# A change to a kernel

A Trainium2 kernel in Tile. Each change is traced through the code before it is run; then its result is given, and at the end why.

## The inputs

From the reference program:

~~~python
D_MODEL = 1024
BATCH = 1
SEQ = 512
DEPTH = 2
CHUNK = 64
N_META = 16
Q_BLOCK = 128
PAD = Q_BLOCK - N_META
N_A_LAYERS = DEPTH // 2
N_B_LAYERS = DEPTH - N_A_LAYERS
RMS_EPS = 1e-6
GN_EPS = 1e-5
ROPE_THETA = 10000.0
MASK_VALUE = -1e30
RET_HEADS = 4
RET_QK_DIM = D_MODEL // RET_HEADS
RET_V_DIM = 2 * D_MODEL // RET_HEADS
RET_IN = 2 * RET_HEADS * RET_QK_DIM + 2 * RET_HEADS * RET_V_DIM
MLA_HEADS = 8
MLA_NOPE = 128
MLA_ROPE = 64
MLA_V = 128
MLA_Q_RANK = 768
MLA_KV_RANK = 512
FFN_HIDDEN = ((8 * D_MODEL + 3 * 256 - 1) // (3 * 256)) * 256
kernel_name = "yoco_retention_mla_meta_chunk_causal_trunk"
_drawn_inputs = setup_inputs
def setup_inputs(seed: int = 0) -> dict:
    key = jax.random.key(seed)
    ks = jax.random.split(key, 24)
    f32 = jnp.float32
    res = (2 * DEPTH) ** -0.5
    def w(k, shape, fan_in, scale=1.0):
        return jax.random.normal(k, shape, f32) * (fan_in ** -0.5) * scale
    def gain(k, shape):
        return 1.0 + 0.02 * jax.random.normal(k, shape, f32)
    return {
        "x": jax.random.normal(ks[0], (BATCH, SEQ, D_MODEL), f32),
        "meta": jax.random.normal(ks[1], (N_META, D_MODEL), f32),
        "norm_mix_g": gain(ks[2], (DEPTH, D_MODEL)),
        "norm_ffn_g": gain(ks[3], (DEPTH, D_MODEL)),
        "ret_w_in": w(ks[4], (N_A_LAYERS, D_MODEL, RET_IN), D_MODEL),
        "ret_gn_g": gain(ks[5], (N_A_LAYERS, RET_HEADS * RET_V_DIM)),
        "ret_w_o": w(ks[6], (N_A_LAYERS, RET_HEADS * RET_V_DIM, D_MODEL), RET_HEADS * RET_V_DIM, res),
        "mla_norm_kv_g": gain(ks[7], (D_MODEL,)),
        "mla_w_kv_a": w(ks[8], (D_MODEL, MLA_KV_RANK + MLA_ROPE), D_MODEL),
        "mla_kv_a_norm_g": gain(ks[9], (MLA_KV_RANK,)),
        "mla_w_kv_b": w(ks[10], (MLA_KV_RANK, MLA_HEADS * (MLA_NOPE + MLA_V)), MLA_KV_RANK),
        "mla_w_q_a": w(ks[11], (N_B_LAYERS, D_MODEL, MLA_Q_RANK), D_MODEL),
        "mla_q_a_norm_g": gain(ks[12], (N_B_LAYERS, MLA_Q_RANK)),
        "mla_w_q_b": w(ks[13], (N_B_LAYERS, MLA_Q_RANK, MLA_HEADS * (MLA_NOPE + MLA_ROPE)), MLA_Q_RANK),
        "mla_w_o": w(ks[14], (N_B_LAYERS, MLA_HEADS * MLA_V, D_MODEL), MLA_HEADS * MLA_V, res),
        "ffn_w1": w(ks[15], (DEPTH, D_MODEL, FFN_HIDDEN), D_MODEL),
        "ffn_w3": w(ks[16], (DEPTH, D_MODEL, FFN_HIDDEN), D_MODEL),
        "ffn_w2": w(ks[17], (DEPTH, FFN_HIDDEN, D_MODEL), FFN_HIDDEN, res),
        "final_g": gain(ks[18], (D_MODEL,)),
    }
def setup_inputs(seed=0):
    import zlib
    import numpy as np
    out = dict(_drawn_inputs(seed))
    spreads = {}
    factors = {'norm_mix_g': 4.311,
     'norm_ffn_g': 5.255,
     'ret_gn_g': 8.0,
     'mla_norm_kv_g': 8.0,
     'mla_kv_a_norm_g': 8.0,
     'mla_q_a_norm_g': 8.0,
     'final_g': 2.907}
    for name, (base, spread) in spreads.items():
        noise = np.random.default_rng([zlib.crc32(name.encode()), seed]).standard_normal(out[name].shape)
        drawn = base * np.exp(spread * noise) if base else spread * noise
        out[name] = __import__('jax').numpy.asarray(drawn.astype(out[name].dtype))
    for name, factor in factors.items():
        out[name] = (out[name] * factor).astype(out[name].dtype)
    return out
~~~

## The kernel

This version passes the check below. Parts that the changes do not touch are left out, as marked.

~~~python
from contextlib import ExitStack
from functools import partial
import numpy as np
import concourse.bacc as bacc
import concourse.bass as bass
import concourse.tile as tile
from concourse import mybir
from concourse.bass_utils import run_bass_kernel_spmd
F32 = mybir.dt.float32
F32R = mybir.dt.float32r
BF16 = mybir.dt.bfloat16
AF = mybir.ActivationFunctionType
ALU = mybir.AluOpType
AX = mybir.AxisListType
PSUM = bass.MemoryType.PSUM
P = 128
D = 1024
KD = D // P
SEQ = 512
META = 16
T = SEQ + META
HT = T // 2
CHUNK = 64
RH = 4
RDV = 512
MH = 8
NOPE = 128
ROPE = 64
QRANK = 768
KVRANK = 512
HID = 2816
KH = HID // P
XOFF = 144
TW = XOFF + SEQ
RMS_EPS = 1e-6
GN_EPS = 1e-5
MASK = -1e30
WC = 1024
SLOTS = 61
GAINS = {"mix0": (0, 8), "ffn0": (8, 8), "kv": (16, 8), "mix1": (24, 8), "ffn1": (32, 8),
         "final": (40, 8), "kva": (48, 4), "qa": (52, 6), "gn": (58, 16)}
NG = 74
def drain(steps):
    for _ in steps:
        pass
class Filler:
    def __init__(self, work):
        self.work = work
    def step(self):
        while self.work:
            first = next(iter(self.work))
            try:
                return next(self.work[first])
            except StopIteration:
                del self.work[first]
    def until(self, name):
        while name in self.work:
            first = next(iter(self.work))
            drain(self.work.pop(first))
class Head:
    def __init__(self, k, kn, v, vi, qn, qr, krh, krl):
        self.k, self.nc = k, k.nc
        self.kn, self.v, self.vi, self.qn, self.qr, self.krh, self.krl = kn, v, vi, qn, qr, krh, krl
        self.p = [None] * 4
    def scores(self, i):
        nc = self.nc
        scale = (NOPE + ROPE) ** -0.5
        kn, qn = self.kn, self.qn
        qs = slice(i * P, (i + 1) * P)
        nk = META + P * (i + 1)
        ps = self.k.ps()
        spans = [(0, max(nk, 256))] if nk <= 512 else [(0, HT), (HT, HT)]
        for b, (c0, w) in enumerate(spans):
            out = ps[:, b * 512 : b * 512 + w]
            cs = slice(c0, c0 + w)
            terms = [(qn[0], kn[0]), (qn[0], kn[1]), (qn[1], kn[0]), (self.qr, self.krh), (self.qr, self.krl)]
            m0 = nk - CHUNK - c0
            masked = 0 <= m0 < w
            for t, (x, y) in enumerate(terms):
                nc.tensor.matmul(out, x[:, qs], y[:, cs], start=t == 0, stop=t == 4 and not masked)
            if masked:
                nc.tensor.matmul(ps[:, b * 512 + m0 : b * 512 + m0 + CHUNK], self.k.ma, self.k.mb,
                                 start=False, stop=True)
        one = len(spans) == 1
        sv = ps[:, :nk] if one else self.k.halves(ps)
        p = self.p[i] = self.k.temp()
        pv = p[:, :nk] if one else self.k.two(p)
        mx = self.k.small.tile([P, 4], F32, tag="mx", name=self.k.name("mx"))
        nc.vector.tensor_reduce(out=mx[:, 0:1], in_=sv, op=ALU.max, axis=AX.X if one else AX.XY)
        nc.vector.tensor_scalar(out=mx[:, 1:2], in0=mx[:, 0:1], scalar1=-scale, scalar2=None, op0=ALU.mult)
        nc.scalar.activation(out=pv, in_=sv, func=AF.Exp, scale=scale, bias=mx[:, 1:2], accum_out=mx[:, 2:3])
        nc.vector.reciprocal(out=mx[:, 3:4], in_=mx[:, 2:3])
        nc.vector.tensor_scalar(out=p[:, :nk], in0=p[:, :nk], scalar1=mx[:, 3:4], scalar2=None, op0=ALU.mult)
    def weights(self, i):
        k, nc, p = self.k, self.nc, self.p[i]
        qs = slice(i * P, (i + 1) * P)
        if i == 0:
            self.ph = k.tp.tile([P, 4, SEQ], F32R, tag="pth", name=k.name("pth"), bufs=1)
            self.pl = k.tp.tile([P, 4, SEQ], F32R, tag="ptl", name=k.name("ptl"), bufs=1)
            self.mh, self.ml = (z[:META, 2:4, 0:256] for z in (self.ph, self.pl))
            for z in (self.ph, self.pl):
                nc.vector.memset(z.bitcast(F32)[:, 3, 256:384], 0.0)
        pt = k.ps()
        for j in range(i + 1):
            nc.tensor.transpose(pt[:, j * P : (j + 1) * P], p[:, META + j * P : META + (j + 1) * P], k.ident)
        nc.tensor.transpose(pt[:META, 512 : 512 + P], p[:, :META], k.ident)
        ptv = pt[:, : (i + 1) * P].rearrange("p (j q) -> p j q", q=P)
        k.split(self.ph[:, : i + 1, qs], self.pl[:, : i + 1, qs], ptv)
        qm = slice(i % 2 * P, i % 2 * P + P)
        k.split(self.mh[:, i // 2, qm], self.ml[:, i // 2, qm], pt[:META, 512 : 512 + P])
    def values(self):
        k, nc = self.k, self.nc
        po = k.ps()
        for j in range(5):
            vh, vl = (u[:, self.vi * P : (self.vi + 1) * P] for u in self.v[j])
            if j < 4:
                q0 = min(j, 2) * P
                parts = [(po[:, q0:SEQ], self.ph[:, j, q0:], self.pl[:, j, q0:])]
            else:
                parts = [(po[:, c * 256 : (c + 1) * 256], self.mh[:, c], self.ml[:, c]) for c in range(2)]
            for c, (out, ph, pl) in enumerate(parts):
                for t, (x, y) in enumerate(((vh, ph), (vh, pl), (vl, ph))):
                    nc.tensor.matmul(out, x, y, start=j == 0 and t == 0, stop=j == 4 and c == 1 and t == 2)
        hi, lo = k.slot(F32R), k.slot(F32R)
        k.split(hi[:, :SEQ], lo[:, :SEQ], po[:, :SEQ])
        return hi, lo
class Kernel:
    def __init__(self, ctx, tc, a):
        self.tc, self.nc, self.a = tc, tc.nc, a
        nc = self.nc
        self.cp = ctx.enter_context(tc.tile_pool(name="const", bufs=1))
        self.wp = ctx.enter_context(tc.tile_pool(name="wts", bufs=3))
        self.sp = ctx.enter_context(tc.tile_pool(name="acts", bufs=SLOTS))
        self.tp = ctx.enter_context(tc.tile_pool(name="temps", bufs=4))
        self.small = ctx.enter_context(tc.tile_pool(name="small", bufs=6))
        self.pp = ctx.enter_context(tc.tile_pool(name="psum", bufs=4, space=PSUM))
        self.n = 0
    def name(self, s):
        self.n += 1
        return f"{s}_{self.n}"
    def slot(self, dtype=F32):
        return self.sp.tile([P, T], dtype, tag="slot", name=self.name("s"))
    def temp(self):
        return self.tp.tile([P, T], F32, tag="tmp", name=self.name("t"))
    def ps(self):
        return self.pp.tile([P, 1024], F32, tag="ps", name=self.name("ps"))
    def const(self, shape, dtype=F32, name=None, src=None, eng=None):
        t = self.cp.tile(shape, dtype, tag=name, name=name)
        if src is not None:
            (eng or self.nc.gpsimd).dma_start(out=t, in_=src)
        return t
    @staticmethod
    def halves(ps):
        return ps.rearrange("p (h c) -> p h c", h=2)[:, :, :HT]
    @staticmethod
    def two(x):
        return x.rearrange("p (h c) -> p h c", h=2)
    def view(self, ps, full):
        return self.halves(ps) if full else ps[:, :SEQ]
    def cols(self, x, full):
        return self.two(x[:, :T]) if full else x[:, :SEQ]
    def tt(self, out, a, b, op):
        self.nc.vector.tensor_tensor(out=out, in0=a, in1=b, op=op)
    def split(self, hi, lo, src):
        self.nc.scalar.copy(out=hi, in_=src)
        self.tt(lo, src, hi.bitcast(F32), ALU.subtract)
    def split_scaled(self, hi, lo, src, scale):
        self.nc.scalar.activation(out=hi, in_=src, func=AF.Copy, scale=scale)
        self.nc.vector.scalar_tensor_tensor(
            out=lo, in0=src, scalar=scale, in1=hi.bitcast(F32), op0=ALU.mult, op1=ALU.subtract)
    def weight_tiles(self):
        return (self.wp.tile([P, WC], F32, tag="raw", name=self.name("raw")),
                self.wp.tile([P, WC], F32R, tag="whi", name=self.name("whi")),
                self.wp.tile([P, WC], F32R, tag="wlo", name=self.name("wlo")))
    def weights(self, src, n=WC):
        raw, hi, lo = self.weight_tiles()
        self.nc.sync.dma_start(out=raw[:, :n], in_=src)
        self.split(hi[:, :n], lo[:, :n], raw[:, :n])
        return hi, lo
    def mm(self, ps, w, x, first, last, full):
        mm = self.nc.tensor.matmul
        for i, (p, q) in enumerate(((0, 0), (0, 1), (1, 0))):
            s, e = first and i == 0, last and i == 2
            if full:
                for h in range(2):
                    mm(ps[:, h * 512 : h * 512 + HT], w[p], x[q][:, h * HT : (h + 1) * HT], start=s, stop=e)
            else:
                mm(ps[:, :SEQ], w[p], x[q], start=s, stop=e)
    def gemm(self, src, m0, nm, x, full, chunk_k=8, evac=None, mid=None):
        nk = len(x)
        for m in range(m0, m0 + nm):
# ... lines 192 to 202 left out
    def pair(self, x, full):
        n = T if full else SEQ
        return x[0][:, :n], x[1][:, :n]
    def square_add(self, acc, x, first):
        if first:
            self.nc.scalar.activation(out=acc, in_=x, func=AF.Square)
        else:
            t = self.temp()
            tv = t[:, : acc.shape[-1]]
            self.nc.scalar.activation(out=tv, in_=x, func=AF.Square)
            self.tt(acc, acc, tv, ALU.add)
    def colsum(self, acc, full):
        ps = self.ps()
        if full:
            for h in range(2):
                self.nc.tensor.matmul(ps[:, h * 512 : h * 512 + HT], self.ones, acc[:, h * HT : (h + 1) * HT],
                                      start=True, stop=True)
        else:
            self.nc.tensor.matmul(ps[:, :SEQ], self.ones, acc[:, :SEQ], start=True, stop=True)
        return ps
    def rstd(self, r, acc, n, eps, full):
        ps = self.colsum(acc, full)
        rv = self.cols(r, full)
        self.nc.scalar.activation(out=rv, in_=self.view(ps, full), func=AF.Sqrt, scale=1.0 / n, bias=eps)
        w = T if full else SEQ
        self.nc.vector.reciprocal(out=r[:, :w], in_=r[:, :w])
    def g(self, name, i):
        o = GAINS[name][0] + i
        return self.gains[:, o : o + 1]
    def run(self):
        nc, a = self.nc, self.a
        self.h = [self.const([P, T], name=f"h{k}") for k in range(KD)]
        self.gains = self.const([P, P], name="gains", src=a["gains"], eng=nc.sync)
        self.ones = self.const([P, P], name="ones")
        nc.vector.memset(self.ones, 1.0)
        self.eps_rms = self.const([P, 1], name="eps_rms")
        nc.vector.memset(self.eps_rms, RMS_EPS)
        self.eps_gn = self.const([P, 1], name="eps_gn")
        nc.vector.memset(self.eps_gn, GN_EPS)
        self.retention()
        self.ffn(0, True, self.prep_mla)
        self.mla()
        self.ffn(1, False, None)
    def prep(self, k, name, acc, full):
        v = self.h[k] if full else self.h[k][:, META:]
        n = T if full else SEQ
        hi, lo = self.slot(F32R), self.slot(F32R)
        self.split_scaled(hi[:, :n], lo[:, :n], v, self.g(name, k))
        if acc is not None:
            self.square_add(acc[:, :n], v, k == 0)
        return hi, lo
    def prep_ffn(self, layer, k):
        if k == 0:
            self.acc, self.x = self.slot(), []
        self.x.append(self.prep(k, f"ffn{layer}", self.acc, layer == 0))
    def prep_mla(self, k):
        if k == 0:
            self.acc, self.x, self.xq = self.slot(), [], []
        self.x.append(self.prep(k, "kv", self.acc, True))
        self.xq.append(self.prep(k, "mix1", None, False))
    def retention(self):
        nc, a = self.nc, self.a
        src = (a["w_k"][0], a["w_k"][1], a["w_q"][0])
# ... lines 266 to 298 left out
        self.xm = self.meta_tiles(x, "xm")
        r = self.slot()
        self.rstd(r, acc, D, self.eps_rms[:, 0:1], True)
        rc = self.const([P, 5], name="rc")
# ... lines 303 to 306 left out
        nc.vector.memset(rc, 1.0)
        for lo, hi, n in ((0, 4, P), (4, 5, META)):
            nc.vector.tensor_scalar(out=rc[:n, lo:hi], in0=pc[:n, lo:hi], scalar1=1.0 / D, scalar2=RMS_EPS,
                                    op0=ALU.mult, op1=ALU.add)
        nc.vector.reciprocal(out=rc, in_=rc)
        cr, sr = self.slot(), self.slot()
        self.tt(cr, ct, r, ALU.mult)
        self.tt(sr, st, r, ALU.mult)
        project = None
        for hd in range(RH):
            dec = self.tp.tile([P, TW], F32, tag="pth", name=self.name("dec"), bufs=1)
            nc.gpsimd.dma_start(out=dec, in_=a["decay"][hd])
            decm = self.tp.tile([META, T], F32, tag="ptl", name=self.name("decm"), bufs=1)
            nc.gpsimd.dma_start(out=decm, in_=a["decay_meta"][hd])
            if hd:
                pk, pq = [], []
                drain(self.gemm(a["w_k"], 2 * hd, 2, x, True, evac=lambda m, ps: pk.append(ps)))
                next(project)
                k = self.rotate(pk, ct, st)
                drain(project)
                drain(self.gemm(a["w_q"], 2 * hd, 2, x, True, evac=lambda m, ps: pq.append(ps)))
                values = self.ret_values(hd, x)
                next(values)
            q = self.rotate(pq, cr, sr)
            v = next(values)
            sc = self.ret_scores(q, k, dec, decm, rc)
            drain(values)
            o = self.ret_out(sc, v)
            gate = []
            def silu_gate(m, ps):
                t = self.temp()
                self.tt(self.two(t), self.halves(ps), self.two(r), ALU.mult)
                s = self.slot()
                nc.scalar.activation(out=s, in_=t, func=AF.Silu)
                gate.append(s)
            gates = self.gemm(a["w_g"], 4 * hd, 4, x, True, evac=silu_gate)
            y = []
            for _ in self.group_norm(hd, o, gate, y):
                next(gates, None)
            drain(gates)
            project = self.ret_project(hd, y)
        drain(project)
    def rotate(self, got, c, s):
        p1, p2 = (self.halves(p) for p in got)
        out = []
        for (u, cu), (w, cw), op in (((p1, c), (p2, s), ALU.subtract), ((p1, s), (p2, c), ALU.add)):
            m1, m2 = self.temp(), self.temp()
            self.tt(self.two(m1), u, self.two(cu), ALU.mult)
            self.tt(self.two(m2), w, self.two(cw), ALU.mult)
            self.tt(m1, m1, m2, op)
            hi, lo = self.slot(F32R), self.slot(F32R)
            self.split(hi, lo, m1)
            out.append((hi, lo))
        return out
    def meta_tiles(self, x, name):
        t = self.const([P, len(x), 48], F32R, name=name)
        self.nc.vector.memset(t.bitcast(F32), 0.0)
        for k, z in enumerate(x):
            for i in range(2):
                self.nc.scalar.copy(out=t[:, k, 32 * i : 32 * i + META], in_=z[i].bitcast(F32)[:, :META])
        return t
    def token_rows(self, x, xm, w, j, hi, lo):
        mm = self.nc.tensor.matmul
        ps = self.ps()
        last = len(x) - 1
        if j < 4:
            c = slice(META + P * j, META + P * (j + 1))
            for k in range(last + 1):
                for i, (p, q) in enumerate(((0, 0), (0, 1), (1, 0))):
                    mm(ps[:, :256], x[k][p][:, c], w[k][q], start=k == 0 and i == 0, stop=k == last and i == 2)
            self.split(hi, lo, ps[:, :256])
            return
        for k in range(last + 1):
            for i in (1, 0) if k else (0, 1):
                if i == 0:
                    mm(ps[:48, :256], xm[:, k], w[k][0], start=k == 0, stop=k == last)
                else:
                    mm(ps[:META, :256], xm[:, k, :META], w[k][1], start=False, stop=False)
        t = self.temp()[:META, :256]
        self.nc.scalar.copy(out=t, in_=ps[32:48, :256])
        self.tt(t, ps[:META, :256], t, ALU.add)
        self.split(hi, lo, t)
    def ret_values(self, hd, x):
        v = [(self.slot(F32R), self.slot(F32R)) for _ in range(5)]
        for c in range(2):
            src = self.a["w_v"][2 * hd + c]
            w = [self.weights(src[:, i * WC : (i + 1) * WC]) for i in range(2)]
            w = [[u[:, (k % 4) * 256 : (k % 4 + 1) * 256] for u in w[k // 4]] for k in range(KD)]
            if c == 0:
                yield
            for j in range(5):
                n = P if j < 4 else META
                self.token_rows(x, self.xm, w, j, *(z[:n, c * 256 : (c + 1) * 256] for z in v[j]))
            yield v
    def ret_scores(self, q, k, dec, decm, rc):
        nc = self.nc
        out = []
        for j in range(5):
            t0, n = (META + P * j, P) if j < 4 else (0, META)
            hs = (0, 1) if j in (0, 1, 4) else (1,)
            ps = self.ps()
            for half in hs:
                i = 0
                for d in range(2):
                    for p, s in ((0, 0), (0, 1), (1, 0)):
                        nc.tensor.matmul(ps[:n, half * 512 : half * 512 + HT], k[d][p][:, t0 : t0 + n],
                                         q[d][s][:, half * HT : (half + 1) * HT], start=i == 0, stop=i == 5)
                        i += 1
            c0 = hs[0] * HT
            w = T - c0
            d0 = c0 + P - P * j
            table = decm if j == 4 else dec[:, d0 : d0 + w]
            t = self.temp()
            if len(hs) == 2:
                pv, tv, dv = self.halves(ps)[:n], self.two(t)[:n], self.two(table)
            else:
                pv, tv, dv = ps[:n, 512 : 512 + HT], t[:n, :w], table
            nc.vector.scalar_tensor_tensor(out=tv, in0=pv, scalar=rc[:n, j : j + 1], in1=dv,
                                           op0=ALU.mult, op1=ALU.mult)
            if j == 3:
                hi, lo = out[2][0], out[2][1]
                off = HT
            else:
                hi, lo = self.slot(F32R), self.slot(F32R)
                off = 0
            self.split(hi[:n, off : off + w], lo[:n, off : off + w], t[:n, :w])
            out.append((hi, lo, off, hs, n))
        return out
    def ret_out(self, sc, v):
        o = []
        for vt in range(4):
            ps = self.ps()
            for half in range(2):
                js = [j for j in range(5) if half in sc[j][3]]
                for j in js:
                    hi, lo, off, hs, n = sc[j]
                    c0 = off + (half * HT if len(hs) == 2 else 0)
                    for i, (p, s) in enumerate(((0, hi), (0, lo), (1, hi))):
                        self.nc.tensor.matmul(ps[:, half * 512 : half * 512 + HT],
                                              v[j][p][:n, vt * P : (vt + 1) * P], s[:n, c0 : c0 + HT],
                                              start=j == js[0] and i == 0, stop=j == js[-1] and i == 2)
            t = self.slot()
            self.nc.scalar.copy(out=self.two(t), in_=self.halves(ps))
            o.append(t)
        return o
    def group_norm(self, hd, o, gate, y):
        nc = self.nc
        s = self.temp()
        self.tt(s, o[0], o[1], ALU.add)
        self.tt(s, s, o[2], ALU.add)
        self.tt(s, s, o[3], ALU.add)
        yield
        mu = self.halves(self.colsum(s, True))
        sq = self.temp()
        for vt in range(4):
            ov = self.two(o[vt])
            nc.vector.scalar_tensor_tensor(out=ov, in0=mu, scalar=-1.0 / RDV, in1=ov, op0=ALU.mult, op1=ALU.add)
            self.square_add(sq, o[vt], vt == 0)
        yield
        rs = self.temp()
        self.rstd(rs, sq, RDV, self.eps_gn[:, 0:1], True)
        for vt in range(4):
            while len(gate) <= vt:
                yield
            nc.vector.scalar_tensor_tensor(out=o[vt], in0=o[vt], scalar=self.g("gn", 4 * hd + vt), in1=rs,
                                           op0=ALU.mult, op1=ALU.mult)
            self.tt(o[vt], o[vt], gate[vt], ALU.mult)
            hi, lo = self.slot(F32R), self.slot(F32R)
            self.split(hi, lo, o[vt])
            y.append((hi, lo))
    def ret_project(self, hd, y):
        for mp in range(KD // 2):
            hi, lo = self.weights(self.a["w_ro"][hd, mp])
# ... lines 480 to 497 left out
        got = []
# ... lines 499 to 512 left out
        def add(m, ps):
            hv = self.two(self.h[m]) if full else self.h[m][:, META:]
            self.tt(hv, self.view(ps, full), hv, ALU.add)
            if part:
                prep(m)
# ... lines 518 to 526 left out
    def mla(self):
# ... lines 528 to 532 left out
        qtr = [self.slot(), self.slot()]
# ... lines 534 to 544 left out
        def evac_kv(m, ps):
            t = self.slot()
            self.tt(self.two(t), self.halves(ps), self.two(r), ALU.mult)
            craw.append(t)
            if m < 4:
                self.square_add(kacc, t, m == 0)
        def evac_q(m, ps):
            z = self.slot()
            self.tt(z[:, :SEQ], ps[:, :SEQ], r[:, META:], ALU.mult)
            qraw.append(z)
            self.square_add(qacc[:, :SEQ], z[:, :SEQ], m == 0)
        drain(self.gemm(a["w_kva"], 0, 5, xkv, True, evac=evac_kv,
                        mid=partial(self.rstd, r, acc, D, self.eps_rms[:, 0:1], True)))
        ckv, cq = [], []
# ... lines 559 to 568 left out
        krh, krl = self.slot(F32R), self.slot(F32R)
# ... lines 570 to 572 left out
        for _ in steps:
            next(norm, None)
        drain(norm)
        self.cm = self.meta_tiles(ckv, "cm")
        kv = [None] * (MH // 2)
        qn = [None] * MH
        qrope, att = [None, None], []
        def keys_values(pr):
            kn = []
            whi, wlo = self.weights(a["w_kbk"][pr])
            for i in range(2):
                ps = self.ps()
                for k in range(4):
                    c = slice((i * 4 + k) * P, (i * 4 + k + 1) * P)
                    self.mm(ps, (whi[:, c], wlo[:, c]), ckv[k], k == 0, k == 3, True)
                hi, lo = self.slot(F32R), self.slot(F32R)
                self.split(self.two(hi), self.two(lo), self.halves(ps))
                kn.append((hi, lo))
                yield
            v = []
            kv[pr] = kn, v
            yield from self.mla_values(pr, ckv, v)
        def query(n):
            def evac(m, ps):
                hi, lo = self.slot(F32R), self.slot(F32R)
                self.split(hi[:, :SEQ], lo[:, :SEQ], ps[:, :SEQ])
                qn[n] = hi, lo
            yield from self.gemm(a["w_qbn"], n, 1, cq, False, evac=evac)
        def rotary(g):
            got = []
            steps = self.gemm(a["w_qbr"], 2 * g, 2, cq, False, evac=lambda m, ps: got.append(ps[:, :SEQ]))
            yield next(steps)
            next(steps)
            qrope[g] = [self.slot(F32R) for _ in range(4)]
            yield from self.rotate_queries(got, qtr, qrope[g], urgent=g == 0)
        def project(pairs, g):
            w = [self.weights(a["w_mo"][pr, g]) for pr in pairs]
            for m in range(4 * g, 4 * g + 4):
                ps = self.ps()
                for i, pr in enumerate(pairs):
                    for k in range(2):
                        c = slice((m % 4 * 2 + k) * P, (m % 4 * 2 + k + 1) * P)
                        self.mm(ps, (w[i][0][:, c], w[i][1][:, c]), self.pair(att[2 * pr + k], False),
                                i == 0 and k == 0, i == len(pairs) - 1 and k == 1, False)
                hv = self.h[m][:, META:]
                self.tt(hv, ps[:, :SEQ], hv, ALU.add)
                if MH // 2 - 1 in pairs:
                    self.prep_ffn(1, m)
                yield
        first, second = keys_values(0), keys_values(1)
        next(first)
        norm = self.normed(qraw, qacc, "qa", QRANK, False, cq)
        next(norm)
        drain(first)
        for i, _ in enumerate(norm):
            if i % 2:
                next(second)
# ... lines 630 to 636 left out
        filler = Filler(order)
        prev = None
        for n in range(MH):
            pr, i = divmod(n, 2)
            filler.until(f"q{n}")
            kn, v = kv[pr]
            cur = Head(self, kn[i], v, i, qn[n], qrope[n // 4][n % 4], krh, krl)
            cur.scores(0)
            filler.step()
            if prev:
                prev.weights(3)
            filler.step()
            cur.scores(1)
            filler.step()
            if prev:
                att.append(prev.values())
            cur.scores(2)
            cur.weights(0)
            filler.step()
            cur.scores(3)
            cur.weights(1)
            filler.step()
            cur.weights(2)
            prev = cur
        prev.weights(3)
        filler.step()
        att.append(prev.values())
        filler.until("p2")
        drain(project([3], 0))
        drain(project([2, 3], 1))
    def normed(self, raw, acc, name, n, full, out):
        w = T if full else SEQ
        r = self.slot()
        self.rstd(r, acc, n, self.eps_rms[:, 0:1], full)
        yield
        for k, z in enumerate(raw):
            self.nc.vector.scalar_tensor_tensor(out=z[:, :w], in0=z[:, :w], scalar=self.g(name, k), in1=r[:, :w],
                                                op0=ALU.mult, op1=ALU.mult)
            hi, lo = self.slot(F32R), self.slot(F32R)
            self.split(hi[:, :w], lo[:, :w], z[:, :w])
            out.append((hi, lo))
            yield
    def mla_values(self, pr, ckv, out):
        w = self.weights(self.a["w_kbv"][pr])
        w = [[u[:, k * 256 : (k + 1) * 256] for u in w] for k in range(4)]
        v = [(self.slot(F32R), self.slot(F32R)) for _ in range(2)]
        vm = self.slot(F32R)
        for j in range(5):
            if j < 4:
                c = (j % 2) * 256
                out.append([u[:, c : c + 256] for u in v[j // 2]])
            else:
                out.append((vm[:META, :256], vm[:META, 256:512]))
            self.token_rows(ckv, self.cm, w, j, *out[j])
            yield
    def rotate_queries(self, got, tr, heads, urgent):
        p1, p2 = got
        c, s = (z[:, :SEQ] for z in tr)
        parts = []
        for u, w, op in ((c, s, ALU.subtract), (s, c, ALU.add)):
            m1, m2 = self.slot()[:, :SEQ], self.slot()[:, :SEQ]
            self.tt(m1, p1, u, ALU.mult)
            self.tt(m2, p2, w, ALU.mult)
            parts.append((m1, m2, op))
        for half, (m1, m2, op) in enumerate(parts):
            self.tt(m1, m1, m2, op)
            hi, lo = (self.slot(F32R)[:, :SEQ] for _ in range(2))
            self.split(hi, lo, m1)
            for j in range(4):
                to, of = half * 32, slice(32 * j, 32 * j + 32)
                if urgent:
                    self.nc.scalar.copy(out=heads[j][to : to + 32, :SEQ], in_=m1[of])
                else:
                    self.nc.gpsimd.dma_start(out=heads[j][to : to + 32, :SEQ], in_=hi[of])
                self.nc.gpsimd.dma_start(out=heads[j][64 + to : 96 + to, :SEQ], in_=lo[of])
            if half == 0:
                yield
    def finish(self, src, x):
        nc = self.nc
        n = SEQ // 2
        acc, r = self.slot(), self.slot()
        kept = {}
        def norm(half):
            tok = slice(half * n, (half + 1) * n)
            frames = slice(META + half * n, META + (half + 1) * n)
            ps = self.ps()
            nc.tensor.matmul(ps[:, :n], self.ones, acc[:, tok], start=True, stop=True)
            nc.scalar.activation(out=r[:, tok], in_=ps[:, :n], func=AF.Sqrt, scale=1.0 / D, bias=self.eps_rms[:, 0:1])
            nc.vector.reciprocal(out=r[:, tok], in_=r[:, tok])
            for k in range(KD):
                hv = self.h[k][:, frames]
                nc.vector.scalar_tensor_tensor(out=hv, in0=hv, scalar=self.g("final", k), in1=r[:, tok],
                                               op0=ALU.mult, op1=ALU.mult)
                nc.sync.dma_start(out=self.a["outT"][:, k, tok], in_=hv)
        for half in range(2):
            tok = slice(half * n, (half + 1) * n)
            frames = slice(META + half * n, META + (half + 1) * n)
            for m in range(KD):
                w = kept.get(m)
                if w is None:
                    w = []
                    for k0, k1 in ((0, 8), (8, KH // 2)):
                        raw, hi, lo = self.weight_tiles()
                        nc.sync.dma_start(out=raw[:, : (k1 - k0) * P], in_=src[m][:, k0 * P : k1 * P])
                        for k in range(k0, k1, 4):
                            c = slice((k - k0) * P, (min(k + 4, k1) - k0) * P)
                            if m > 1:
                                z = [self.slot(F32R)[:, : c.stop - c.start] for _ in range(2)]
                            else:
                                z = hi[:, c], lo[:, c]
                            self.split(z[0], z[1], raw[:, c])
                            w.append(z)
                    if m > 1:
                        kept[m] = w
                ps = self.ps()
                for k in range(len(x)):
                    hi, lo = (z[:, k % 4 * P : (k % 4 + 1) * P] for z in w[k // 4])
                    xh, xl = (z[:, tok] for z in x[k])
                    for i, (p, q) in enumerate(((hi, xh), (hi, xl), (lo, xh))):
                        nc.tensor.matmul(ps[:, :n], p, q, start=k == 0 and i == 0, stop=k == len(x) - 1 and i == 2)
                if half and m == 1:
                    norm(0)
                hv = self.h[m][:, frames]
                self.tt(hv, ps[:, :n], hv, ALU.add)
                self.square_add(acc[:, tok], hv, m == 0)
        norm(1)
def _blocks(w, cols=P):
    k, m = w.shape
    return np.ascontiguousarray(
        w.reshape(k // P, P, m // cols, cols).transpose(2, 1, 0, 3)).reshape(m // cols, P, k // P * cols)
def _angles(dim):
    inv = np.float32(1.0) / (np.float32(10000.0) ** (np.arange(0, dim, 2, dtype=np.float32) / np.float32(dim)))
    ang = np.arange(T, dtype=np.float32)[None, :] * inv.astype(np.float32)[:, None]
    return np.cos(ang).astype(np.float32), np.sin(ang).astype(np.float32)
def _constants():
    c, s = _angles(256)
# ... lines 773 to 775 left out
    qtrig = np.stack([np.tile(c[:, META:], (4, 1)), np.tile(s[:, META:], (4, 1))], 1)
# ... lines 777 to 782 left out
    mm = np.arange(META)[:, None]
# ... lines 784 to 815 left out
    qr = qb[:, :, NOPE:].reshape(QRANK, 2, 4, 2, 32).transpose(0, 1, 3, 2, 4)
# ... lines 817 to 820 left out
def kernel(**inputs):
    arrays = _arrays(inputs)
    nc = bacc.Bacc("TRN2", target_bir_lowering=False, num_devices=1)
    a = {k: nc.dram_tensor(k, v.shape, mybir.dt.from_np(v.dtype), kind="ExternalInput").ap()
         for k, v in arrays.items()}
    a["outT"] = nc.dram_tensor("outT", (P, KD, SEQ), F32, kind="ExternalOutput").ap()
    with tile.TileContext(nc) as tc:
        with ExitStack() as ctx:
            Kernel(ctx, tc, a).run()
    r = run_bass_kernel_spmd(nc, [arrays], core_ids=[0])
    out = np.asarray(r.results[0]["outT"]).transpose(1, 0, 2).reshape(D, SEQ)
    return np.ascontiguousarray(out.T)[None]
~~~

## The check

Each version is built for the chip and then run in the instruction-level simulator with its race detector on. The run must end, and the outputs must be finite and agree with the reference within bounds. A version can fail by a data race, a semaphore race, a deadlock, NaN or inf, wrong values, a read of memory that it has not written, or a refusal by the build. The simulator fills memory that was never written with NaN and refuses most reads of bytes that still belong to an earlier tile. Tile gives a tile its slot at its first write; tiles of one tag take their slots in the order in which the code first writes them, while other ready work may be reordered; a deadlock over slots is found when the kernel is built. The race detector takes semaphore waits and drains, with what follows from them, as order. Queue order serves between TensorE's matmuls and transposes, except in the row-tile case below; on another engine it does not order a compute instruction's write after an earlier compute instruction's read, whatever the distance. It also counts as data races, when nothing orders them, two engines on one PSUM bank and 32-partition quadrant, reads included; two matmuls from different row tiles of one tiling mode into one bank and quadrant; and two Pool instructions in which different Q7 cores both read or both write the same 16 partitions, the cores being counted from each operand's start partition. A wait on an engine's compute instruction covers its earlier compute instructions. Most reads of SBUF or PSUM bytes last written under another tensor's name are refused, padding included.

## Change 1, to the kernel above

~~~diff
--- before.py
+++ after.py
@@ -36,7 +36,7 @@
 GN_EPS = 1e-5
 MASK = -1e30
 WC = 1024
-SLOTS = 61
+SLOTS = 57
 GAINS = {"mix0": (0, 8), "ffn0": (8, 8), "kv": (16, 8), "mix1": (24, 8), "ffn1": (32, 8),
          "final": (40, 8), "kva": (48, 4), "qa": (52, 6), "gn": (58, 16)}
 NG = 74
@@ -58,10 +58,11 @@
             first = next(iter(self.work))
             drain(self.work.pop(first))
 class Head:
-    def __init__(self, k, kn, v, vi, qn, qr, krh, krl):
+    def __init__(self, k, n, kn, v, vi, qn, qr, krh, krl):
         self.k, self.nc = k, k.nc
         self.kn, self.v, self.vi, self.qn, self.qr, self.krh, self.krl = kn, v, vi, qn, qr, krh, krl
         self.p = [None] * 4
+        self.pm = k.meta_p[n % 2]
     def scores(self, i):
         nc = self.nc
         scale = (NOPE + ROPE) ** -0.5
@@ -97,7 +98,6 @@
         if i == 0:
             self.ph = k.tp.tile([P, 4, SEQ], F32R, tag="pth", name=k.name("pth"), bufs=1)
             self.pl = k.tp.tile([P, 4, SEQ], F32R, tag="ptl", name=k.name("ptl"), bufs=1)
-            self.mh, self.ml = (z[:META, 2:4, 0:256] for z in (self.ph, self.pl))
             for z in (self.ph, self.pl):
                 nc.vector.memset(z.bitcast(F32)[:, 3, 256:384], 0.0)
         pt = k.ps()
@@ -106,21 +106,18 @@
         nc.tensor.transpose(pt[:META, 512 : 512 + P], p[:, :META], k.ident)
         ptv = pt[:, : (i + 1) * P].rearrange("p (j q) -> p j q", q=P)
         k.split(self.ph[:, : i + 1, qs], self.pl[:, : i + 1, qs], ptv)
-        qm = slice(i % 2 * P, i % 2 * P + P)
-        k.split(self.mh[:, i // 2, qm], self.ml[:, i // 2, qm], pt[:META, 512 : 512 + P])
+        k.stacked(self.pm[:, qs], pt[:META, 512 : 512 + P], 64)
     def values(self):
         k, nc = self.k, self.nc
         po = k.ps()
-        for j in range(5):
-            vh, vl = (u[:, self.vi * P : (self.vi + 1) * P] for u in self.v[j])
-            if j < 4:
-                q0 = min(j, 2) * P
-                parts = [(po[:, q0:SEQ], self.ph[:, j, q0:], self.pl[:, j, q0:])]
-            else:
-                parts = [(po[:, c * 256 : (c + 1) * 256], self.mh[:, c], self.ml[:, c]) for c in range(2)]
-            for c, (out, ph, pl) in enumerate(parts):
-                for t, (x, y) in enumerate(((vh, ph), (vh, pl), (vl, ph))):
-                    nc.tensor.matmul(out, x, y, start=j == 0 and t == 0, stop=j == 4 and c == 1 and t == 2)
+        c = slice(self.vi * P, (self.vi + 1) * P)
+        for j in range(4):
+            vh, vl = (u[:, c] for u in self.v[j])
+            q0 = min(j, 2) * P
+            ph, pl = self.ph[:, j, q0:], self.pl[:, j, q0:]
+            for t, (x, y) in enumerate(((vh, ph), (vh, pl), (vl, ph))):
+                nc.tensor.matmul(po[:, q0:SEQ], x, y, start=j == 0 and t == 0, stop=False)
+        nc.tensor.matmul(po[:, :SEQ], self.v[4][:, c], self.pm[:, :SEQ], start=False, stop=True)
         hi, lo = k.slot(F32R), k.slot(F32R)
         k.split(hi[:, :SEQ], lo[:, :SEQ], po[:, :SEQ])
         return hi, lo
@@ -164,6 +161,11 @@
     def split(self, hi, lo, src):
         self.nc.scalar.copy(out=hi, in_=src)
         self.tt(lo, src, hi.bitcast(F32), ALU.subtract)
+    def stacked(self, dst, src, lo_at):
+        hi_at = 96 - lo_at
+        self.nc.scalar.copy(out=dst[:META], in_=src)
+        self.tt(dst[lo_at : lo_at + META], src, dst[:META].bitcast(F32), ALU.subtract)
+        self.nc.scalar.copy(out=dst[hi_at : hi_at + META], in_=src)
     def split_scaled(self, hi, lo, src, scale):
         self.nc.scalar.activation(out=hi, in_=src, func=AF.Copy, scale=scale)
         self.nc.vector.scalar_tensor_tensor(
@@ -235,6 +237,10 @@
         self.gains = self.const([P, P], name="gains", src=a["gains"], eng=nc.sync)
         self.ones = self.const([P, P], name="ones")
         nc.vector.memset(self.ones, 1.0)
+        self.meta_v = [self.const([80, RDV], F32R, name=f"meta_v{i}") for i in range(2)]
+        self.meta_p = [self.const([80, T], F32R, name=f"meta_p{i}") for i in range(2)]
+        for z in self.meta_v + self.meta_p:
+            nc.gpsimd.memset(z.bitcast(F32), 0.0)
         self.eps_rms = self.const([P, 1], name="eps_rms")
         nc.vector.memset(self.eps_rms, RMS_EPS)
         self.eps_gn = self.const([P, 1], name="eps_gn")
@@ -329,7 +335,7 @@
                 next(values)
             q = self.rotate(pq, cr, sr)
             v = next(values)
-            sc = self.ret_scores(q, k, dec, decm, rc)
+            sc = self.ret_scores(q, k, dec, decm, rc, self.meta_p[hd % 2])
             drain(values)
             o = self.ret_out(sc, v)
             gate = []
@@ -365,7 +371,7 @@
             for i in range(2):
                 self.nc.scalar.copy(out=t[:, k, 32 * i : 32 * i + META], in_=z[i].bitcast(F32)[:, :META])
         return t
-    def token_rows(self, x, xm, w, j, hi, lo):
+    def token_rows(self, x, xm, w, j, out):
         mm = self.nc.tensor.matmul
         ps = self.ps()
         last = len(x) - 1
@@ -374,7 +380,7 @@
             for k in range(last + 1):
                 for i, (p, q) in enumerate(((0, 0), (0, 1), (1, 0))):
                     mm(ps[:, :256], x[k][p][:, c], w[k][q], start=k == 0 and i == 0, stop=k == last and i == 2)
-            self.split(hi, lo, ps[:, :256])
+            self.split(*out, ps[:, :256])
             return
         for k in range(last + 1):
             for i in (1, 0) if k else (0, 1):
@@ -385,9 +391,10 @@
         t = self.temp()[:META, :256]
         self.nc.scalar.copy(out=t, in_=ps[32:48, :256])
         self.tt(t, ps[:META, :256], t, ALU.add)
-        self.split(hi, lo, t)
+        self.stacked(out, t, 32)
     def ret_values(self, hd, x):
-        v = [(self.slot(F32R), self.slot(F32R)) for _ in range(5)]
+        v = [(self.slot(F32R), self.slot(F32R)) for _ in range(4)]
+        vm = self.meta_v[hd % 2]
         for c in range(2):
             src = self.a["w_v"][2 * hd + c]
             w = [self.weights(src[:, i * WC : (i + 1) * WC]) for i in range(2)]
@@ -395,10 +402,10 @@
             if c == 0:
                 yield
             for j in range(5):
-                n = P if j < 4 else META
-                self.token_rows(x, self.xm, w, j, *(z[:n, c * 256 : (c + 1) * 256] for z in v[j]))
-            yield v
-    def ret_scores(self, q, k, dec, decm, rc):
+                cs = slice(c * 256, (c + 1) * 256)
+                self.token_rows(x, self.xm, w, j, [z[:, cs] for z in v[j]] if j < 4 else vm[:, cs])
+            yield v, vm
+    def ret_scores(self, q, k, dec, decm, rc, sm):
         nc = self.nc
         out = []
         for j in range(5):
@@ -423,28 +430,35 @@
                 pv, tv, dv = ps[:n, 512 : 512 + HT], t[:n, :w], table
             nc.vector.scalar_tensor_tensor(out=tv, in0=pv, scalar=rc[:n, j : j + 1], in1=dv,
                                            op0=ALU.mult, op1=ALU.mult)
+            if j == 4:
+                self.stacked(sm, t[:META], 64)
+                continue
+            off = 0
             if j == 3:
                 hi, lo = out[2][0], out[2][1]
                 off = HT
             else:
                 hi, lo = self.slot(F32R), self.slot(F32R)
-                off = 0
-            self.split(hi[:n, off : off + w], lo[:n, off : off + w], t[:n, :w])
-            out.append((hi, lo, off, hs, n))
-        return out
+            self.split(hi[:, off : off + w], lo[:, off : off + w], t[:, :w])
+            out.append((hi, lo, off, hs))
+        return out, sm
     def ret_out(self, sc, v):
+        mm = self.nc.tensor.matmul
+        (sc, sm), (v, vm) = sc, v
         o = []
         for vt in range(4):
             ps = self.ps()
+            c = slice(vt * P, (vt + 1) * P)
             for half in range(2):
-                js = [j for j in range(5) if half in sc[j][3]]
-                for j in js:
-                    hi, lo, off, hs, n = sc[j]
+                out = ps[:, half * 512 : half * 512 + HT]
+                for j in range(4):
+                    hi, lo, off, hs = sc[j]
+                    if half not in hs:
+                        continue
                     c0 = off + (half * HT if len(hs) == 2 else 0)
                     for i, (p, s) in enumerate(((0, hi), (0, lo), (1, hi))):
-                        self.nc.tensor.matmul(ps[:, half * 512 : half * 512 + HT],
-                                              v[j][p][:n, vt * P : (vt + 1) * P], s[:n, c0 : c0 + HT],
-                                              start=j == js[0] and i == 0, stop=j == js[-1] and i == 2)
+                        mm(out, v[j][p][:, c], s[:, c0 : c0 + HT], start=j == 0 and i == 0, stop=False)
+                mm(out, vm[:, c], sm[:, half * HT : (half + 1) * HT], start=False, stop=True)
             t = self.slot()
             self.nc.scalar.copy(out=self.two(t), in_=self.halves(ps))
             o.append(t)
@@ -640,7 +654,7 @@
             pr, i = divmod(n, 2)
             filler.until(f"q{n}")
             kn, v = kv[pr]
-            cur = Head(self, kn[i], v, i, qn[n], qrope[n // 4][n % 4], krh, krl)
+            cur = Head(self, n, kn[i], v, i, qn[n], qrope[n // 4][n % 4], krh, krl)
             cur.scores(0)
             filler.step()
             if prev:
@@ -680,14 +694,13 @@
         w = self.weights(self.a["w_kbv"][pr])
         w = [[u[:, k * 256 : (k + 1) * 256] for u in w] for k in range(4)]
         v = [(self.slot(F32R), self.slot(F32R)) for _ in range(2)]
-        vm = self.slot(F32R)
         for j in range(5):
             if j < 4:
                 c = (j % 2) * 256
                 out.append([u[:, c : c + 256] for u in v[j // 2]])
             else:
-                out.append((vm[:META, :256], vm[:META, 256:512]))
-            self.token_rows(ckv, self.cm, w, j, *out[j])
+                out.append(self.meta_v[pr % 2][:, :256])
+            self.token_rows(ckv, self.cm, w, j, out[j])
             yield
     def rotate_queries(self, got, tr, heads, urgent):
         p1, p2 = got
~~~

### Trace

1. Hunks in order.
- `SLOTS` goes from 61 to 57: tag `slot`, pool `acts`.
- `Head.__init__` takes `n` and picks `k.meta_p[n % 2]`.
- `Head.weights` drops `mh`/`ml` (columns of `ph`/`pl`) and writes `self.pm[:, qs]` through `stacked`.
- `values` does j = 0..3 as before, then one matmul over 80 rows.
- `stacked` is new.
- `run` adds four const tiles, `meta_v0/1` [80, 512] and `meta_p0/1` [80, 528], cleared by GpSimd.
- `token_rows`, `ret_values`, `ret_scores`, `ret_out` and `mla_values` route the meta block through these tiles. The slots dropped are two in `ret_values`, two in `ret_scores` and one `vm` per pair.
- Nothing in `finish`, `ffn` or `gemm` changes.

2. Arithmetic of `stacked`. For values `lo_at` = 32, so `hi_at` = 64: rows 0-15 hi, 32-47 lo, 64-79 hi. For weights `lo_at` = 64, so `hi_at` = 32: rows 0-15 hi, 32-47 hi, 64-79 lo. The contraction gives vh·ph + vl·ph + vh·pl, the three old terms. Rows 16-31 and 48-63 are zero by `nc.gpsimd.memset(z.bitcast(F32), 0.0)` and no later write names them. The sum is right.

3. Operand legality. The subtract reads `src` and `dst[:META]`, both starting at partition 0, and writes at 32 or 64. Its two SBUF inputs therefore share a quadrant, which is what the Trainium skill's Vector page asks. With `src` = `pt[:META, 512:640]` only one tensor input is in PSUM. The GpSimd memset touches only SBUF. In `ret_out` each half writes 264 columns inside its own bank. Closed.

4. Is the accumulation flag order intact? In `values`, the j = 0, t = 0 matmul covers `po[:, 0:512]` with start, the rest add, and the meta matmul has `stop=True`. In `ret_out`, half 0 takes j = 0, 1 and (by `hs`) not 2, 3; half 1 takes 0..3. j = 0 is in both, so `start=j == 0 and i == 0` fires in each bank. Good.

5. Do `ph`/`pl` still hold written bytes where they are read? For j = 3, `q0` = 256, columns 256-383 come from the memset and 384-511 from `weights(3)`. For j = 2, columns 256-511 come from `weights(2)` and `weights(3)`. For j = 1 columns 128 onward, and for j = 0 all of them, are written. The old meta bytes are no longer read.

6. Space. Four slots fewer frees 4 × 528 × 4 = 8448 bytes per partition. The new tiles take 2 × 2048 + 2 × 2112 = 8320. The total falls by 128 bytes, so a pool set that fit still fits.

7. Does the new single storage of `meta_v` get overwritten too early? `meta_v[pr % 2]` for pair 2 replaces pair 0's rows; if `mla_values(2)` were traced through its fifth step before head 1's `values()`, head 1 would use pair 2's rows. The filler's `order` is in the left-out lines of `mla`, so this stays open. `meta_p[n % 2]` is safe: head n + 2 writes it in `weights(0)`, after `prev.values()` of head n + 1.

8. Slots in retention. `ret_values` lost two and `ret_scores` two, matching the four fewer in the pool while both are live. In MLA only one `vm` per live pair goes, perhaps two or three in all, against four removed; the full count there needs left-out lines.

9. Slots in `finish`, where nothing was saved. Per m the groups are: `(0, 8)` gives k = 0 and 4; `(8, KH // 2)` = (8, 11) gives k = 8. That is 3 groups. With `if m > 1`, each takes `[self.slot(F32R)... for _ in range(2)]`, so 6 slots per m. For m = 2..7 that makes 36 slots, all put in `kept` and read again in the second half.

10. The others live at that time. `acc` is first written at half 0, m = 0, and read by `norm(1)` at the end: 1 slot. `x` is indexed by `k // 4` into three groups of 4, 4 and 3 blocks, so it has 11 entries, each a hi/lo pair read over `tok` of both halves. If these sit in `slot` tiles, that is 22. `r` is first written in `norm(0)`, at half 1, m = 1, before any kept weight is last read: 1 more.

11. Are the entries of `x` in slots? The lines of `ffn` that make them are left out. The printed pools bear on it: `tmp` has 4 buffers, `wts` rotates three per tag, and `pth`/`ptl` hold 2048 columns each, 4 activations apiece, too few for 22. The 512-column F32R shape matches `self.slot(F32R)` as used everywhere else. If `x` were elsewhere, keeping all eight m would need only 48 + 2 slots and `m > 1` would serve no purpose; with `x` in slots, 36 + 22 + 2 = 60 fits 61 and a seventh m (66) does not. The condition agrees with this count exactly.

12. Run it with 57. Before the kept weights, 22 + 1 = 23 slots are live. After m = 2: 29; m = 3: 35; m = 4: 41; m = 5: 47; m = 6: 53. For m = 7, group k = 0 takes 55, k = 4 takes 57, and k = 8 asks for the 58th and 59th. None is free.

13. Can anything release one by running early? A kept tile of m = 2 is released only after its matmuls in half 1. Those write a `ps` tile, and `ps` tiles get their slots in code order, so they come after half 0, m = 7's `ps`. That m's last matmuls (k = 8..10) need the very slots being asked for. `x` and `acc` are also read in half 1. So the split at m = 7 waits on half 1's m = 2, and that m waits behind m = 7: the `ps` tile of `norm(0)` is first written before its own, by a matmul that reads `acc`, to which m = 7's products must still be added. In the old code 59 and then 60 fit in 61.

14. Weighing. The stacked arithmetic, operand rules, PSUM flags and bytes close. The `meta_v` reuse is open but would show only in a run. The slot shortage in `finish` does not depend on the schedule and is met when the kernel is built. The forecast is a deadlock over `slot` tiles at half 0, m = 7; the one assumption is that the 11 hidden pairs live in that tag.

Verdict before the run: it deadlocks (chance of passing: 8 in 100).

### Result

The version deadlocked.

~~~text
DeadlockException: Deadlock detected!
Tile s_2014_14614 (needed by I-14616, InstTensorCopy from kernel.py::162) is waiting for a slot of tag 'slot' of pool 'acts' (bufs=57); all of that tag's slots are held by s_1795_13480, s_1796_13481, s_1807_13552, s_1808_13553, s_1819_13624, s_1820_13625, s_1831_13696, s_1832_13697, s_1843_13768, s_1844_13769, s_1855_13840, s_1856_13841, s_1867_13912, s_1868_13913, s_1879_13984, s_1880_13985, s_1891_14056, s_1892_14057, s_1903_14128, s_1904_14129, s_1915_14200, s_1916_14201, s_1917_14204, s_1937_14312, s_1938_14313, s_1939_14316, s_1940_14317, s_1944_14324, s_1945_14325, s_1951_14370, s_1952_1 [cut]
If the tiles on a line above must be live at the same time, raise bufs= for their tag or give some of them another tag.
  line 840, in kernel: with tile.TileContext(nc) as tc:
~~~

## Trying a fix

Step 12 found it: `s_2014` is the hi tile of m = 7, k = 8, the 58th slot against `bufs=57`. The printed holders, a list cut short, begin with 22 hidden tiles, then `acc`. Keeping one m fewer cures it. Step 7's open `meta_v` reuse is closed too.

~~~diff
--- before.py
+++ after.py
@@ -700,5 +700,6 @@
                 out.append([u[:, c : c + 256] for u in v[j // 2]])
             else:
-                out.append(self.meta_v[pr % 2][:, :256])
+                c0 = pr // 2 * 256
+                out.append(self.meta_v[pr % 2][:, c0 : c0 + 256])
             self.token_rows(ckv, self.cm, w, j, out[j])
             yield
@@ -754,5 +755,5 @@
                         for k in range(k0, k1, 4):
                             c = slice((k - k0) * P, (min(k + 4, k1) - k0) * P)
-                            if m > 1:
+                            if m > 2:
                                 z = [self.slot(F32R)[:, : c.stop - c.start] for _ in range(2)]
                             else:
@@ -760,5 +761,5 @@
                             self.split(z[0], z[1], raw[:, c])
                             w.append(z)
-                    if m > 1:
+                    if m > 2:
                         kept[m] = w
                 ps = self.ps()
~~~

Kept weights fall to 5 × 6 = 30 slots; with 22 and 2 that is 54 of 57. m = 2 reloads through `wts`, as m = 0 and 1 do. SBUF does not grow. The four pairs get separate 256-column blocks of `meta_v`, so no pair overwrites another. Every earlier slot was granted before `s_2014`, so an earlier shortage is unlikely. A race or wrong value that the build failure hid is the remaining risk. Chance of passing: 88 in 100.

The patched version passed the check.

The run confirms that the build passes m = 7 and that the outputs agree in the simulator; the patched version was not run on a chip. The patch cures the shortage. It gives up keeping m = 2's weights, which are loaded and split again in the second half. The `meta_v` columns were not tested alone: whether the old reuse ever did harm rests on the left-out `order`, so that hunk is not proven needed.

## Why change 1 failed

The rule is that `kept` must fit the `slot` tag together with `x` and `acc`, because the second half reads `x`, `acc` and the kept pieces again, and its m = 2 comes behind m = 7's products: `norm(0)` reads `acc`, and its `ps` tile is first written before m = 2's. It follows from `finish` and from the holders in the message. `SLOTS = 61` protected these lines before, with a need of 59 in the first half, which left room for `r` as the 60th.

On a chip. The build stops while the instructions are being ordered, so no program exists and nothing reaches a chip.

The trace in hindsight. Steps 9 to 13 decided it, and step 12 named the very request refused. Step 10 has one slip: it is `w` that is indexed by `k // 4`, while `x` is indexed by `k` itself. Its 11 entries still follow, from `for k in range(len(x))` over the 8 + 3 weight blocks of the two groups. Step 11 inferred where `x` lives without the left-out `ffn` lines; the 11 pairs among the holders confirm it. Step 8's MLA count was settled by the build getting as far as `finish`, and then by the patched version's pass with the same 57 slots. Step 7's doubt over `meta_v[pr % 2]` was never run by itself, since the patched version gives the four pairs separate columns, chosen by `pr // 2`.

To carry over. When a change lowers `bufs` because some phases hold fewer tiles, recount the peak of every other phase that uses the same tag, above all one that keeps tiles for a second pass, such as `kept` in `finish`.
